# A change to a kernel

A Trainium2 kernel in raw Bass. Each change is traced through the code before it is run; then its result is given, and at the end why.

## The inputs

From the reference program:

~~~python
D_MODEL = 1024
BATCH = 1
SEQ = 512
DEPTH = 1
DEC_BATCH = 8
DEC_SEQ = 4
PAST_LEN = 2048
PAGE_SIZE = 128
DN_HEADS = 8
DN_HEAD_DIM = 128
DN_WIDTH = DN_HEADS * DN_HEAD_DIM
CONV_W = 4
DN_CONV_CH = 3 * DN_WIDTH
DN_CHUNK = 64
NSA_HEADS = 16
NSA_KV_HEADS = 2
NSA_GROUP = NSA_HEADS // NSA_KV_HEADS
NSA_HEAD_DIM = 64
NSA_WIDTH = NSA_HEADS * NSA_HEAD_DIM
NSA_KV_WIDTH = NSA_KV_HEADS * NSA_HEAD_DIM
CMP_BLOCK = 32
CMP_STRIDE = 16
CMP_RATIO = CMP_BLOCK // CMP_STRIDE
SLC_BLOCK = 64
N_SELECT = 16
WINDOW = 512
Q_BLOCK = 64
N_EXPERTS = 64
TOP_K = 6
N_GROUPS = 8
TOPK_GROUPS = 4
D_EXPERT = 256
D_SHARED = 256
ROUTED_SCALE = 2.5
MOE_BLOCK = 128
D_IN_PROJ = 4 * DN_WIDTH + 2 * DN_HEADS + NSA_WIDTH + 6 * NSA_KV_WIDTH + 3 * NSA_HEADS + 2 * D_MODEL
DEEPNORM_ALPHA = (2.0 * DEPTH) ** 0.25
DEEPNORM_BETA = (8.0 * DEPTH) ** -0.25
LN_EPS = 1e-5
RMS_EPS = 1e-6
NEG = -1e30
FORCE_BONUS = 1e6
F32 = jnp.float32
kernel_name = 'hybrid_gdn_nsa_moe_deepnorm_step'
~~~

The reference program's inputs, by name, type and shape:

~~~text
x_prompt: float32 [1, 512, 1024]
x_sample: float32 [8, 4, 1024]
cache_cmp_kv: float32 [1, 160, 128, 2, 2, 64]
cache_slc_kv: float32 [1, 160, 128, 2, 2, 64]
cache_win_kv: float32 [1, 8, 512, 2, 2, 64]
state_delta_S: float32 [1, 8, 8, 128, 128]
state_delta_conv: float32 [1, 8, 3, 3072]
page_table: int32 [8, 16]
w_in: float32 [1, 1024, 8000]
dn_conv_w: float32 [1, 4, 3072]
dn_A_log: float32 [1, 8]
dn_dt_bias: float32 [1, 8]
dn_norm_w: float32 [1, 128]
nsa_cmp_w1: float32 [1, 2, 2048, 64]
nsa_cmp_pos: float32 [1, 2, 32, 64]
nsa_cmp_w2: float32 [1, 2, 64, 64]
w_out: float32 [1, 1024, 1024]
ln1_g: float32 [1, 1024]
ln1_b: float32 [1, 1024]
w_router: float32 [1, 1024, 64]
b_router: float32 [1, 64]
w_exp_gate: float32 [1, 64, 1024, 256]
w_exp_up: float32 [1, 64, 1024, 256]
w_exp_down: float32 [1, 64, 256, 1024]
w_sh_gate: float32 [1, 1024, 256]
w_sh_up: float32 [1, 1024, 256]
w_sh_down: float32 [1, 256, 1024]
ln2_g: float32 [1, 1024]
ln2_b: float32 [1, 1024]
~~~

## The kernel

This version passes the check below. Parts that the changes do not touch are left out, as marked.

~~~python
from contextlib import ExitStack
import numpy as np
import concourse.bass as bass
from concourse import mybir
D = 1024
NP_TOK = 512
NB, NT = 8, 4
NS_TOK = NB * NT
NTOK = NP_TOK + NS_TOK
PAST, PAGE, NPOOL = 2048, 128, 160
NPG = PAST // PAGE
H, DH = 8, 128
CH = 3 * H * DH
QH, KVH, G, HD = 16, 2, 8, 64
# ... lines 15 to 44 left out
SLOPES = [2.0 ** (-(j + 1) / 2.0) for j in range(QH)]
def shape_constants():
# ... lines 47 to 64 left out
    slope = (2.0 ** (-8.0 * np.arange(1, QH + 1, dtype=f) / QH)).astype(f)
# ... lines 66 to 73 left out
    c["cmp_bias"] = bias.transpose(1, 0, 2, 3).reshape(P, 4 * QH * NCMP_P).astype(f)
    c["cmp_any"] = ok.any(-1).T.astype(f)
    row = np.arange(P)
    rb, rh, rt, rg = row // 64, row // 32 % 2, row // 8 % 4, row % 8
    rs, rq = slope[rh * 8 + rg][:, None], (PAST + rt)[:, None]
    col = np.arange(PAST)
    key = col // 256 * 256 + col % P * 2 + col // P % 2
    c["cmp_bias_s"] = (-8.0 * rs * (rq - c_end[None, :]).astype(f)).astype(f)
    c["slc_bias_s"] = (-8.0 * rs * (rq - key[None, :]).astype(f)).astype(f)
    wk = PAST - WIN + np.arange(WIN)
# ... lines 84 to 92 left out
    c["row_head"] = (np.arange(3 * QH)[None, :] // 3 == (rh * 8 + rg)[:, None]).astype(f)
    c["key_block"] = np.where(np.arange(32)[:, None] == key[None, :] // 64, 0x3F80, 0).astype(np.uint16)
# ... lines 95 to 120 left out
    away = np.broadcast_to(away, (P, 4, QH, 2, 4))
    c["aug_table"] = (-sl[None, None, :, None, None] * away.astype(f)).reshape(P, QH * 32).astype(f)
# ... lines 123 to 127 left out
def build(nc, io):
# ... lines 129 to 133 left out
    with ctx:
        def sb(name, shape, dt=fp32):
# ... lines 136 to 169 left out
        arena = sb("arena", [P, ARENA])
# ... lines 171 to 223 left out
        wq8 = b(NB, 2, NT)
        vo8 = b(2, NS_TOK)
        vn = b(NTILE, P)
        S = [b(P), b(P)]
        Sb = b(NB, P)
        Sn = b(NB, P)
        assert a.at <= b.at
        oT = b(NTOK)
        sgz = b(2, NTOK)
        cg = b(3, 27)
        assert b.at <= ARENA - RING * D, b.at
        q = Carve()
        qA = q(QH, NP_TOK)
        assert q.at == MGB
        mgB = q(8, NTOK)
        gt = q(NTILE, QH * 3)
        kcT_s = q(NB, NCMP_S)
        vc_s = q(NB, P)
        kcT_p = q(2, 32)
        vc_p = q(P)
        knT = q(2, NS_TOK)
        QD = q(NB, 64)
        low = q.at
        q.at = low
        pos_rows = q(2, P)
        W2 = q(2, HD)
        gk = q(2, 2 * NCMP_S)
        gv = q(2, 2 * NCMP_S)
        part = q(4, NCMP_S)
        hsum = q(4, NCMP_S)
        cbias = q(2)
        pair_row = q(1)
        W1 = q(2, 8, P)
        ring = q(GRING, 512)
        assert q.at <= ARENA - RING * D
        kvT_p = q(16, 2, 34).rearrange("p (s c) h x -> p s c h x", s=2)
        kvT = [q(8, 2, 256), xT.rearrange("p k n -> p (k n)")[:, 0:8 * 512].rearrange("p (q h x) -> p q h x", q=8, h=2)]
        tail = ARENA - 1300
        few = tail - 1267
        assert q.at <= tail
        q.at = tail
        dist = q(NP_TOK)
        aug_table = q(4, QH * 2, 4)
        tri_cap = q(2, P)
        key_slope = q(QH)
        cmp_any = q(4)
        assert q.at <= ARENA, q.at
        q.at = low
        KA = q(4, NP_TOK)
        hbias = q(4, NP_TOK)
        PcT = q(4, NP_TOK)
        aug = [q(4, P), q(4, P)]
        neg_max = q(4, QH * 2)
        sums = q(4, QH * 2)
        lsum = q(4, QH * 2)
        lgt = q(4, QH * 3)
        cst = [q(QH) for _ in range(4)]
        sc_p = [q(2, NP_TOK), q(2, NP_TOK)]
        KB = xT.rearrange("p k n -> p (k n)")[:, 0:4 * NP_TOK].rearrange("p (a n) -> p a n", a=4)
        PTp = [q(2, 5 * 512)]
        at = q.at
        PTp.append(q(2, 5 * 512))
        assert q.at <= few, (q.at, few)
        q.at = at
        sc_c = q(4, QH, 32)
        assert q.at <= at + 5 * 1024
        cmp_bias = ring[:, 12:16].rearrange("p g c -> p (g c)")[:, 0:4 * QH * NCMP_P].rearrange("p (t h c) -> p t h c", t=4, h=QH)
        bf16 = mybir.dt.bfloat16
# ... lines 292 to 301 stand in the diff
        win_bias_s = q(WIN)
        cmp_bias_s = q(NCMP_S)
        cover = q(NBLK)
        forced = q(NBLK)
        kv_rows = q(2)
        row_tok = q(4, P)
        row_head = q(3 * QH)
        assert q.at <= tail, (q.at, tail)
        q.at = tail
        key_block = q(PAST // 2).bitcast(bf16)
        new_bias_s = q(4, NS_TOK)
        group = q(P)
        assert q.at <= ARENA, q.at
        pages_at = lambda v: v.rearrange("p (g c) -> p g c", c=512)
        early = arena[:, 8192 + 8 * NTOK + NTILE * QH * 3:][:, 0:4 * 512]
        halves = [pages_at(early), split]
        seq_rows = [[lowbuf[:, g] for g in range(8)],
                    [pages_at(flat[1][:, 4096:8192])[:, g] for g in range(8)],
                    [flat[0][:, (2304, 0)[g // 4] + g % 4 * 512:][:, 0:512] for g in range(8)],
                    [pages_at(flat[1][:, 0:4096])[:, g] for g in range(8)],
                    [pages_at(win_raw.rearrange("p a t c -> p (a t c)"))[:, g] for g in range(8)],
                    [halves[g // 4][:, g % 4] for g in range(8)]]
        seq_rows += seq_rows[0:2]
        spare = Carve()
        spare.at = 0
        spare_flat = kvt.rearrange("p t c -> p (t c)")
        def sp_(*shape):
            n = width(shape)
            ap = spare_flat[:, spare.at:spare.at + n]
            spare.at += n
            assert spare.at <= NTILE * KVW, spare.at
            return shaped(ap, shape)
        PTs = sp_(17, P)
        acc = sp_(4, HD)
        hts = sp_(8, NS_TOK)
        kept_t = sp_(4 * P // 2).bitcast(bf16)
        kept = sp_(2, NBLK)
        sel = sp_(3, NBLK)
        imp = sp_(NBLK)
        gate = sp_(4, 3)
        kvg = sp_(4, 3, 2)
        low_s = sp_(2, 5)
        neg_s = sp_(2)
        sum_s = sp_(2)
        inv_s = sp_(2)
        kr = sp_(2, 2)
        m8s = sp_(8)
        assert spare.at <= 4 * KVW
        NPRJ = 16 - EARLY
        STATS = [(h, h + 2) for h in range(0, QH, 2)]
        STEPS = 4 * QH
        issued = lambda hd: 10 + 6 * hd if hd < 3 else 4 * hd + 16
        AT_STATS = [issued(2 * g) for g in range(len(STATS))]
        LOGS_AT = [-1, 0, 2] + [2 * g - 3 for g in range(3, len(STATS))]
        STATS_AT = [-1, 1, 3] + [2 * g - 2 for g in range(3, len(STATS))]
# ... lines 357 to 363 stand in the diff
        SCORE_CHUNKS = {-1: 1, 0: 5, 1: 2}
        score_end = [sum(SCORE_CHUNKS[br] for _, br in SAMPLE_JOBS[:j + 1]) for j in range(NJOB)]
        keys_end, acc_end, kept_end, weights_end = {}, {}, {}, {}
        turns = 1
        for j in range(NJOB + 2):
            if j < NJOB:
                turns += TILES[SAMPLE_JOBS[j][1]] // 2
                keys_end[j] = turns
            if j >= 2 and SAMPLE_JOBS[j - 2][1] == 0:
                turns += 1
                acc_end[SAMPLE_JOBS[j - 2][0]] = turns
            if 3 <= j < NJOB + 3 and SAMPLE_JOBS[j - 3][1] < 0:
                turns += 1
                kept_end[SAMPLE_JOBS[j - 3][0]] = turns
            if 1 <= j <= NJOB:
                turns += TILES[SAMPLE_JOBS[j - 1][1]] // 4 + 1
                weights_end[j - 1] = turns
        d = Carve()
        d.at = KD * NTOK
        x1 = d(NTILE, D)
        lnw = d(4, D)
        Rb = d(NTILE * 9 * NE // 2).bitcast(bf16).rearrange("p (t c e) -> p t c e", t=NTILE, c=9)
        pos = d(NTILE, NE)
        lists = d(2 * P + NE + 1)
        slots, slots_half, room, far = lists[:, 0:P], lists[:, P:2 * P], lists[:, 2 * P:2 * P + NE], lists[:, 2 * P + NE:]
        bnst = d(2, 6)
        lnst = d(4)
        vals = d(6, 3)
        keep_d = d.at
        wout = [v[:, 0:KD // 2 * D].rearrange("p (k n) -> p k n", n=D) for v in flat]
        wr = d(KD, NE)
        brow = d(NE)
        before8 = d(G, G)
        onehot_at = keep_d
        assert d.at == keep_d + NTILE * P
        tokens = d(NTILE, 3)
        routing = d(2 * NE + 2)
        x1p = [d(D), d(D)]
        v8 = d(NTILE, 8)
        cnt = d(NTILE)
        shgu = d(KD, 2 * DE)
        shd = d(2, D)
        shs = [[d(DE) for _ in range(3)] for _ in range(2)]
        loads_end = d.at
        spare.at = 2 * D
        rt = [sp_(NTILE, NE) for _ in range(3)]
        runs = [sp_(NTILE, 32 + NE) for _ in range(2)]
        d.at = 0
        mask2 = d(NTILE, 2, NE)
        rest = mask2
        maskg = d(NTILE, 2, NE)
        maskgT = d(NTILE, P)
        value = d(NTILE, 2, NE)
        gr = [d(NTILE, G, G) for _ in range(2)]
        gs = d(NTILE, G)
        top1, top2, tied = d(NTILE * G), d(NTILE * G), d(NTILE * G)
        key = d(NE)
        perm = d(NE)
        ranks = d(2)
        assert d.at <= KD * NTOK
        d.at = ARENA - 2 * (KD * 2 * DE + 2 * D)
        assert loads_end <= d.at, (loads_end, d.at)
        wgu = [d(2, KD, DE), d(2, KD, DE), xT.rearrange("p k n -> p (k n)")[:, 0:KD * 2 * DE].rearrange("p (a k n) -> p a k n", a=2, k=KD)]
        wde = [d(2, D), d(2, D), spare_flat[:, 0:2 * D].rearrange("p (k n) -> p k n", k=2)]
        d.at = onehot_at
        onehot = [d(NTILE * P // 2).bitcast(bf16).rearrange("p (t s) -> p t s", t=NTILE) for _ in range(2)]
        d.at = loads_end - 6 * DE - 2 * D - KD * 2 * DE
        xg = x1p + [d(D)]
# ... lines 432 to 1234 left out
        gate_ready = sem("gate_ready")
        at_banked = sem("at_banked")
        at_max = sem("at_max")
        at_exp = sem("at_exp")
        lsum_ready = sem("lsum_ready")
        aug_ready = sem("aug_ready")
        aug_banked = sem("aug_banked")
        aug_saved = sem("aug_saved")
        px_banked = sem("px_banked")
        px_capped = sem("px_capped")
        px_done = sem("px_done")
        vals_banked = sem("vals_banked")
        acc_used = sem("acc_used")
        slc_in = [sem(f"slc_in{n}") for n in range(NB)]
        win_in = [sem(f"win_in{n}") for n in range(4)]
        late_in = sem("late_in")
        wout_in = sem("wout_in")
        gates_banked = sem("gates_banked")
        kvg_ready = sem("kvg_ready")
        tr_banked = sem("tr_banked")
        tr_saved = sem("tr_saved")
        sc_banked = sem("sc_banked")
        sd_max = sem("sd_max")
        sd_exp = sem("sd_exp")
        od_banked = sem("od_banked")
        od_saved = sem("od_saved")
        imp_banked = sem("imp_banked")
        imp_saved = sem("imp_saved")
        grp_banked = sem("grp_banked")
        sel_ready = sem("sel_ready")
        of_ready = sem("of_ready")
        page_in = [sem(f"page_in{i}") for i in range(GRING)]
        block_ctx = ExitStack()
        block = block_ctx.enter_context(nc.Block())
        @block.sync
        def _(sp):
            w = io["w_in"][0].rearrange("(k p) n -> p k n", p=P)
            pages = io["page_table"].rearrange("(o b) p -> o (b p)", o=1)
            sp.dma_start(page_all[:, :], pages.to_broadcast([P, NB * NPG])).then_inc(ids_in, 16)
            sp.dma_start(page_ids[0:1, :], pages).then_inc(ids_in, 16)
            sp.dma_start(pair_row, io["pair_row"]).then_inc(ids_in, 16)
            for n in range(LEAD, NPRJ):
                if n >= RING:
                    sp.wait_ge(prj_banked, n - RING + 1)
                c0 = COL_NQ + n * P
                slot = (5 * H + EARLY + n) % RING
                sp.dma_start(wh[slot], w[:, :, c0:c0 + P]).then_inc(wh_in[slot], 16)
            for s in range(2):
                for r in range(2):
                    sp.dma_start(W1[:, s, :, r * HD:r * HD + HD],
                                 io["nsa_cmp_w1"][0, s, r * 1024:r * 1024 + 1024].rearrange("(c q) e -> q c e", q=P)).then_inc(w1_in, 16)
            sp.dma_start(pos_rows[0:16], io["nsa_cmp_pos"][0].rearrange("s (c b) d -> c s (b d)", b=2)).then_inc(c2_in, 16)
            sp.dma_start(W2[0:64], io["nsa_cmp_w2"][0].rearrange("s e f -> e s f")).then_inc(c2_in, 16)
            sp.wait_ge(prj_banked, NPRJ)
            sp.wait_ge(prj_saved, NPRJ)
            sp.dma_start(dist, io["dist"]).then_inc(early_in, 16)
            sp.dma_start(aug_table, io["aug_table"].rearrange("p (t a j) -> p t a j", t=4, j=4)).then_inc(early_in, 16)
            sp.dma_start(tri_cap, io["tri_cap"].rearrange("p (a n) -> p a n", a=2)).then_inc(early_in, 16)
            sp.dma_start(key_slope, io["key_slope"]).then_inc(early_in, 16)
            sp.dma_start(cmp_any, io["cmp_any"]).then_inc(early_in, 16)
            sp.wait_ge(tp_banked, 24)
            sp.dma_start(cmp_bias, io["cmp_bias"].rearrange("p (t h c) -> p t h c", t=4, h=QH)).then_inc(cb_in, 16)
            sp.wait_ge(cmpo_saved, 2 + 8)
            sp.dma_start(KA[64:128], io["aug_rows"].rearrange("r (n m) -> r n m", n=4)).then_inc(att_in, 16)
            for dst, name in ((win_bias_s, "win_bias_s"), (cmp_bias_s, "cmp_bias_s"), (cover[0:NCMP_S], "cover"), (forced, "forced"),
                              (kv_rows, "kv_rows"), (row_head, "row_head")):
                sp.dma_start(dst, io[name]).then_inc(dec_in, 16)
            sp.dma_start(row_tok[0:NS_TOK], io["row_tok"].rearrange("p (a n) -> p a n", a=4)).then_inc(dec_in, 16)
            win_pool = io["cache_win_kv"][0].rearrange("b (t p) s h d -> b p t (s h d)", p=P)
# ... lines 1304 to 1316 stand in the diff
            sp.wait_ge(od_banked, SAMPLE_JOBS.index((1, 0)) + 1)
            for n in range(2):
                sp.dma_start(wout[n], io["w_out"][0].rearrange("(n k p) e -> n p k e", n=2, p=P)[n]).then_inc(wout_in, 16)
            sp.wait_ge(wout_in, 32)
        @block.tensor
        def _(pe):
            mm, tr = nc.tensor.matmul, nc.tensor.transpose
            for n in range(NPRJ):
                slot = (5 * H + EARLY + n) % RING
                if n >= LEAD:
                    pe.wait_ge(wh_in[slot], 16 * ((n - LEAD) // RING + 1))
                if n >= 2:
                    pe.wait_ge(prj_saved, n - 1)
                for half in range(2):
                    for k in range(KD):
                        last = mm(banks[2 * (n % 2) + half][:, 0:HALF], wh[slot][:, k, :],
                                  xT[:, k, half * HALF:(half + 1) * HALF], start=(k == 0), stop=(k == KD - 1))
                last.then_inc(prj_banked, 1)
            pe.wait_ge(prj_saved, NPRJ)
            def turn_block(n):
                f, j = divmod(n, 4)
                if n >= 2:
                    pe.wait_ge(tp_saved_a, n - 1)
                    pe.wait_ge(tp_saved_v, n - 1)
                for g in range(4):
                    group = 16 * (f // 2) + 4 * j + g
                    if f % 2 == 0:
                        pe.wait_ge(page_in[group % GRING], 16 * (group // GRING + 1))
                    for b in range(2):
                        c0 = b * 256 + f % 2 * P
                        last = tr(banks[2 * (n % 2) + g // 2][:, g % 2 * 256 + b * P:g % 2 * 256 + b * P + P],
                                  ring[:, (group + 8) % GRING, c0:c0 + P], ident[:, :])
                last.then_inc(tp_banked, 1)
            def hidden(f, j):
                s = f % 2
                for c in range(2 * j, 2 * j + 2):
                    last = mm(banks[4 + s], W1[:, s, c, :], kvT[s][:, c].rearrange("p h x -> p (h x)"), start=(c == 0), stop=(c == 7))
                if j == 3:
                    last.then_inc(hid_banked, 1)
            def second(f):
                i, s = divmod(f, 2)
                pe.wait_ge(gelu_done, f + 2)
                pe.wait_ge(cmpo_saved, f + 1)
                for h in range(2):
                    half = slice(h * 64, h * 64 + 64)
                    if s == 0:
                        last = mm(banks[6][half, 0:2 * NCMP_S], W2[0:64, 0], gk[0:64, h], start=True, stop=True)
                    else:
                        for b2 in range(2):
                            last = mm(banks[7][0:NCMP_S, b2 * P + h * 64:b2 * P + h * 64 + 64], gv[0:64, h, b2 * NCMP_S:(b2 + 1) * NCMP_S], W2[0:64, 1],
                                      start=True, stop=True)
                last.then_inc(cmpo_banked, 1)
            pe.wait_ge(c2_in, 16 * 2)
            for s in range(2):
                for t in range(4):
                    last = tr(banks[4 + s][:, t * P:t * P + P], kvt[:, t, s * P:s * P + P], ident[:, :])
            for s in range(2):
                last = tr(banks[6][:, s * 16:s * 16 + 16], pos_rows[0:16, s, :], ident[0:16, 0:16])
            last.then_inc(own_banked, 1)
            turn_block(0)
            turn_block(1)
            pe.wait_ge(own_saved, 1)
            pe.wait_ge(own_saved_v, 1)
            pe.wait_ge(w1_in, 16 * 4)
            for s in range(2):
                for c in range(8):
                    last = mm(banks[4 + s][:, 0:68], W1[:, s, c, :], kvT_p[:, s, c].rearrange("p h x -> p (h x)"), start=(c == 0), stop=(c == 7))
                last.then_inc(hid_banked, 1)
# ... lines 1385 to 1407 left out
            def cmp_scores(t):
                if t >= 2:
                    pe.wait_ge(cs_taken, t - 1)
                for hd in range(QH):
# ... lines 1412 to 1423 left out
            def scores(i):
                if i >= STEPS:
                    return
                n, t, br = i // 8, 3 - i % 8 // 2, i % 2
                if i >= 2:
                    pe.wait_ge(at_max, 2 * (i - 1))
                if i in AT_STATS:
                    pe.wait_ge(aug_saved, STATS[AT_STATS.index(i)][1])
# ... lines 1432 to 1436 left out
            def turn_stats(g):
                pe.wait_ge(aug_ready, g + 1)
                pe.wait_ge(at_max, 2 * (min(AT_STATS[g], STEPS) - 1))
# ... lines 1440 to 1442 left out
            def keys_by_queries(hd, part):
# ... lines 1444 to 1447 left out
                else:
                    pe.wait_ge(aug_saved, 2)
                    pe.wait_ge(att_in, 16)
                    pe.wait_ge(cs_taken, 4)
                if part == 0:
                    pe.wait_ge(aug_saved, hd + 1)
# ... lines 1454 to 1456 left out
                last.then_inc(px_banked, 1)
            def values(p, br):
# ... lines 1459 to 1469 left out
                if br == 1:
# ... lines 1471 to 1474 left out
                    last.then_inc(vals_banked, 1)
# ... lines 1476 to 1488 left out
            for hd in range(QH):
# ... lines 1490 to 1520 left out
            def tile_of(job, b2, j):
                pair, br = SAMPLE_JOBS[job]
# ... lines 1523 to 1525 left out
            def keys_turned(job):
                pair, br = SAMPLE_JOBS[job]
                for b2 in range(2):
                    if br == 0:
                        pe.wait_ge(slc_in[2 * pair + b2], 16 * 8)
                    elif br == 1:
                        pe.wait_ge(win_in[pair], 32)
# ... lines 1533 to 1537 left out
            def acc_turned(job):
                pe.wait_ge(od_saved, job + 1)
                bank = turn_bank()
                tr(bank[0:HD, 0:P], acc[:, SAMPLE_JOBS[job][0]], ident[:, :]).then_inc(tr_banked, 1)
            def kept_turned(job):
                pair = SAMPLE_JOBS[job][0]
# ... lines 1544 to 1546 left out
            def weights_turned(job):
                br = SAMPLE_JOBS[job][1]
# ... lines 1549 to 1561 left out
            def job_scores(job):
                pair, br = SAMPLE_JOBS[job]
# ... lines 1564 to 1567 left out
                if br == 0 and pair == 0:
                    pe.wait_ge(tr_saved, kept_end[3])
                    pe.wait_ge(late_in, 16 * 4)
                for c in range(max(TILES[br] // 4, 1)):
                    for b2 in range(2):
# ... lines 1573 to 1575 left out
                        else:
                            last = mm(banks[c][half, :], QD[:, 2 * pair + b2], KTs[:, b2, c * 512:c * 512 + 512], start=True, stop=(br == 1))
                    if br == 0:
                        last = mm(banks[c], kept_t[0:32, pair * P:pair * P + P], key_block[0:32, c * 512:c * 512 + 512], start=False, stop=True)
# ... lines 1580 to 1585 left out
            def group_scores(job):
                pair = SAMPLE_JOBS[job][0]
                pe.wait_ge(late_in, 16 * 4)
# ... lines 1589 to 1592 left out
            def job_values(job):
                pair, br = SAMPLE_JOBS[job]
# ... lines 1595 to 1609 left out
            def block_scores(job):
                pe.wait_ge(imp_saved, SAMPLE_JOBS[job][0])
                mm(banks[3][:, 0:NBLK], PTs[0:NCMP_S, 16], cover[0:NCMP_S], start=True, stop=True).then_inc(imp_banked, 1)
            pe.wait_ge(at_max, 2 * 64)
            pe.wait_ge(aug_saved, 16)
# ... lines 1615 to 1628 left out
            for j in range(NJOB + 2):
                if j < NJOB:
                    keys_turned(j)
                if j >= 2 and SAMPLE_JOBS[j - 2][1] == 0:
                    acc_turned(j - 2)
                if j >= 3 and SAMPLE_JOBS[j - 3][1] < 0:
# ... lines 1635 to 1639 left out
                if 2 <= j and SAMPLE_JOBS[j - 2][1] < 0:
                    group_scores(j - 2)
                if 1 <= j <= NJOB:
                    job_values(j - 1)
                    if SAMPLE_JOBS[j - 1][1] < 0:
                        block_scores(j - 1)
        @block.scalar
        def _(sc):
# ... lines 1648 to 1746 left out
            def exps(i):
                if i >= STEPS:
# ... lines 1749 to 1751 left out
                sc.wait_ge(at_max, 2 * (i + 1))
# ... lines 1753 to 1761 left out
            def weights(hd, part):
                x = 5 * hd + part
                sc.wait_ge(px_capped, x + 1)
                if part == 0 and hd >= 4 and hd % 2 == 0:
                    sc.wait_ge(vals_banked, hd // 2 - 1)
# ... lines 1767 to 1778 left out
            for hd in range(QH):
# ... lines 1780 to 1808 left out
            def keys_saved(job):
                br = SAMPLE_JOBS[job][1]
# ... lines 1811 to 1814 left out
                for b2 in range(2):
                    for c0 in range(0, TILES[br] * P, 512):
                        actv(KTs[:, b2, c0:c0 + 512], turned_bank(), ACT.Copy).then_inc(tr_saved, 1)
            def acc_saved(job):
                pair = SAMPLE_JOBS[job][0]
                src = turned_bank()
                for e in range(2):
                    for b2 in range(2):
                        c0 = pair * 8 + b2 * 4
                        last = actv(hts[e * 64:e * 64 + 64, :, c0:c0 + 4].rearrange("p (k g) t -> p k g t", k=2),
                                    src[0:HD, b2 * 64:b2 * 64 + 64].rearrange("p (k t g e) -> p e k g t", k=2, t=4, e=2)[:, e], ACT.Copy)
                last.then_inc(tr_saved, 1)
            def kept_saved(job):
                pair = SAMPLE_JOBS[job][0]
                actv(kept_t[0:32, pair * P:pair * P + P], turned_bank()[0:32, 0:P], ACT.Copy).then_inc(tr_saved, 1)
            def weights_saved(job):
                pair, br = SAMPLE_JOBS[job]
                sc.wait_ge(od_banked, job)
                sc.wait_ge(imp_banked, len([j for j in CMP_JOBS if j < job]))
                for g in range(TILES[br] // 4):
                    actv(PTs[:, 4 * g:4 * g + 4], turned_bank().rearrange("p (k n) -> p k n", n=P), ACT.Copy).then_inc(tr_saved, 1)
                n = NCMP_S if br < 0 else NS_TOK
                actv(PTs[0:n, 16], turned_bank()[0:n, 0:P], ACT.Copy).then_inc(tr_saved, 1)
            def job_exp(job):
                br = SAMPLE_JOBS[job][1]
                n = NCMP_S if br < 0 else TILES[br] * P + NS_TOK
                b = job % 2
                sc.wait_ge(sd_max, job + 1)
                actv(Ss[b][:, 0:n], Ss[b][:, 0:n], ACT.Exp, scale=-1.0, bias=neg_s[:, b:b + 1], accum_out=sum_s[:, b:b + 1]).then_inc(sd_exp, 1)
            sc.wait_ge(vals_banked, 8)
            actv(knT, turned_bank()[:, 0:2 * NS_TOK].rearrange("p (b n) -> p b n", b=2), ACT.Copy).then_inc(tr_saved, 1)
            for j in range(NJOB + 2):
                if j < NJOB:
                    keys_saved(j)
                if j >= 2 and SAMPLE_JOBS[j - 2][1] == 0:
                    acc_saved(j - 2)
                if j >= 3 and SAMPLE_JOBS[j - 3][1] < 0:
                    kept_saved(j - 3)
                if 1 <= j <= NJOB:
                    weights_saved(j - 1)
                if j < NJOB:
                    job_exp(j)
        @block.gpsimd
        def _(pool):
            step = Steps(pool, pool_step)
            step(nc.gpsimd.memset(QD, 0.0), q_zeroed)
            step(nc.gpsimd.memset(gk[0:64, 0, 0:64], 0.0))
            step(nc.gpsimd.memset(gv[0:64, :, 0:P], 0.0), q_zeroed)
            pair_pool = io["cache_cmp_kv"][0].rearrange("n (j b) s h d -> (n j) (b s h d)", b=2)
            pool.wait_ge(pair_ids_ready, 1)
            pool.wait_ge(prj_banked, NPRJ - RING)
            for g in range(NGRP):
                if g >= GRING:
                    pool.wait_ge(tp_banked, 8 * ((g - GRING) // 16) + 5 + (g - GRING) % 16 // 4)
                pool.sem_inc(gather_turns, 1)
                nc.gpsimd.indirect_dma_start(out=ring[:, (g + 8) % GRING], out_offset=None, in_=pair_pool,
                                             in_offset=bass.IndirectOffsetOnAxis(ap=pair_ids[:, g:g + 1], axis=0),
                                             bounds_check=NPOOL * 64 - 1, oob_is_err=False).then_inc(page_in[g % GRING], 16)
            slc_pool = io["cache_slc_kv"][0].rearrange("n (j b) s h d -> (n j) (b s h d)", b=2)
            def page_pair(seq, g):
                nc.gpsimd.indirect_dma_start(out=seq_rows[seq][g], out_offset=None, in_=slc_pool,
                                             in_offset=bass.IndirectOffsetOnAxis(ap=pair_ids[:, seq * 8 + g:seq * 8 + g + 1], axis=0),
                                             bounds_check=NPOOL * 64 - 1, oob_is_err=False).then_inc(slc_in[seq], 16)
            pool.wait_ge(cmpo_saved, 2 + 8)
            nc.gpsimd.memset(sc_c[:, :, :, NCMP_P:32], 0.0).then_inc(cs_zeroed, 1)
            pool.wait_ge(early_in, 16 * 5)
            for hd in range(QH):
                if hd == 2:
                    for g in range(2):
                        nc.gpsimd.memset(aug[g], 0.0).then_inc(aug_zeroed, 1)
                if hd >= 4:
                    pool.wait_ge(at_max, 16 * ((hd - 4) // 2 + 1))
# ... lines 1887 to 1903 stand in the diff
            pool.wait_ge(od_banked, SAMPLE_JOBS.index((3, 1)) + 1)
            for g in range(8):
                page_pair(4, g)
            pool.wait_ge(od_banked, SAMPLE_JOBS.index((0, 0)) + 1)
            for q_ in (6, 7):
                for g in range(8):
                    page_pair(q_, g)
        @block.vector
        def _(dve):
            step = Steps(dve, dve_step)
            V = nc.vector
            dve.wait_ge(ids_in, 48)
            for half in range(2):
                rows = slice(64 * half, 64 * half + 64)
                every = page_all[rows, :].rearrange("p (g e) -> p g e", e=2)[:, :, half]
                last = V.tensor_scalar(pair_ids[rows, :], every, 64.0, pair_row[rows, 0:1], ALU.mult, ALU.add)
                if half == 0:
                    step(last)
            step(last, pair_ids_ready)
            V.memset(qA[64:128].rearrange("p (n e) m -> p n e m", e=2)[:, :, 1], 0.0).then_inc(rows_zeroed, 1)
            dve.wait_ge(own_banked, 1)
            for s in range(2):
                src = banks[4 + s].rearrange("p (n b) -> p n b", b=2)
                for b in range(2):
                    last = V.tensor_copy(kvT_p[b * 64:b * 64 + 64, s, :, 1, 0:32].rearrange("p q x -> p x q"),
                                         src[64:128, :, b].rearrange("p (x q) -> p x q", q=8))
            last.then_inc(own_saved_v, 1)
            def turned(n):
                f, j = divmod(n, 4)
                dve.wait_ge(tp_banked, n + 1)
                if f >= 2:
                    dve.wait_ge(hid_banked, f + 1)
                src = psum[:, n % 2 * 1024:n % 2 * 1024 + 1024].rearrange("p (g b n) -> p g b n", b=2, n=P)
                for b in range(2):
                    dst = kvT[f % 2][b * 64:b * 64 + 64, :, 1, j * 64:j * 64 + 64].rearrange("p q (g x) -> p g x q", g=4)
                    last = V.tensor_copy(dst, src[64:128, :, b].rearrange("p g (x q) -> p g x q", q=8))
                last.then_inc(tp_saved_v, 1)
            def add_halves(s, width, w, count):
                k = 4 if w == NCMP_S else 2
                dve.wait_ge(half_moved, count)
                V.tensor_tensor(hsum[0:64, 0:k, 0:w], banks[4 + s][0:64, 0:k * width].rearrange("p (a n) -> p a n", n=width)[:, :, 0:w],
                                part[0:64, 0:k, 0:w], ALU.add).then_inc(half_added, 1)
            for n in range(2):
                turned(n)
            add_halves(0, 34, 33, 1)
            dve.wait_ge(bias_saved, 2)
            add_halves(1, 34, 33, 2)
            for n in range(2, 4):
                turned(n)
            dve.wait_ge(gt_tanh, 1)
            step(V.tensor_scalar(mgB, mgB, 1.0, 0.5, ALU.add, ALU.mult))
            step(V.tensor_scalar(gt[:, 0:4], gt[:, 0:4], 1.0, 0.5, ALU.add, ALU.mult))
            step(V.tensor_scalar(gt[0:NS_TOK, 4], gt[0:NS_TOK, 4], 1.0, 0.5, ALU.add, ALU.mult), gt_ready)
            for f in range(8):
                if f < 7:
                    for j in range(4):
                        turned(4 * f + 4 + j)
                dve.wait_ge(gelu_done, f + 1)
                add_halves(f % 2, P, NCMP_S, f + 3)
            dve.wait_ge(cmpo_banked, 1 + 8)
            for br in range(2):
                dve.wait_ge(kt_banked, br + 1)
                V.tensor_copy(KA[0:64, 2 * br + 1], banks[br][64:128, :])
                V.tensor_copy(KB[64:128, 2 * br + 1], banks[br][64:128, :]).then_inc(kt_saved_v, 1)
            g4 = gt.rearrange("p t (h b) -> p t h b", b=3)
            dve.wait_ge(cmpo_saved, 2 + 8)
            dve.wait_ge(early_in, 16 * 5)
            dve.wait_ge(cs_zeroed, 1)
            dve.wait_ge(cb_in, 16)
            step(V.tensor_scalar(lgt, gt[:, 0:4], 1e-38, None, ALU.max), gate_ready)
            wide = lambda v: v.rearrange("p (h o) -> p h o", o=1).to_broadcast([P, QH, NCMP_P])
# ... lines 1975 to 1993 left out
            def maxima(i):
                if i >= STEPS:
# ... lines 1996 to 2002 left out
                for e in range(2):
                    hd = 2 * n + e
                    c = hd * 2 + br
                    V.tensor_tensor_reduce(out=sc_p[i % 2][:, e, 0:w], in0=banks[2 * (i % 2) + e][:, 0:w],
                                           in1=hbias[:, hd % 4, NP_TOK - w:], scale=-0.125, scalar=3e38, op0=ALU.add, op1=ALU.min,
                                           accum_out=neg_max[:, t, c:c + 1]).then_inc(at_max, 1)
# ... lines 2009 to 2022 left out
            def stats_turned(g):
                dve.wait_ge(aug_banked, g + 1)
                dve.wait_ge(rows_zeroed, 1)
                for hd in range(*STATS[g]):
                    r = (hd - STATS[g][0]) * 32
                    V.tensor_copy(qA[64:72, hd], banks[1][r:r + 8, :]).then_inc(aug_saved, 1)
            def cap(hd, part):
                x = 5 * hd + part
                dve.wait_ge(px_banked, x + 1)
# ... lines 2032 to 2037 left out
            def merge(p):
                dve.wait_ge(vals_banked, p + 1)
# ... lines 2040 to 2050 left out
            for t in range(4):
                every = aug_table[:, t].rearrange("p (h b) j -> p h b j", b=2)
                lg = lgt[:, t].rearrange("p (h b o) -> p h b o", b=3, o=1)[:, :, 1:3].to_broadcast([P, QH, 2, 4])
# ... lines 2054 to 2061 left out
            for hd in range(QH):
# ... lines 2063 to 2079 left out
                    cmp_max(2)
                if hd == 1:
                    cmp_share(2)
                cap(hd, 3)
                for i in due(hd, 2):
                    maxima(i)
                if hd < 2:
                    cmp_share(2 * hd + 1)
                cap(hd, 4)
                if hd >= 2 and hd % 2 == 0:
                    merge(hd // 2 - 1)
            merge(7)
            def job_max(job):
                pair, br = SAMPLE_JOBS[job]
                b = job % 2
                if job >= 2:
                    dve.wait_ge(tr_banked, weights_end[job - 2])
                done = score_end[job] - SCORE_CHUNKS[br]
                if br < 0:
                    dve.wait_ge(sc_banked, done + 1)
                    V.tensor_tensor_reduce(out=Ss[b][:, 0:NCMP_S], in0=banks[0][:, 0:NCMP_S], in1=cmp_bias_s, scale=-0.125, scalar=3e38,
                                           op0=ALU.add, op1=ALU.min, accum_out=neg_s[:, b:b + 1]).then_inc(sd_max, 1)
                    return
                bias = (slc_bias_s, win_bias_s)[br]
                nc_ = TILES[br] // 4
                for c in range(nc_ + 1):
                    dve.wait_ge(sc_banked, done + c + 1)
                    cs = slice(c * 512, c * 512 + (512 if c < nc_ else NS_TOK))
                    src, in1 = (banks[c], bias[:, cs]) if c < nc_ else (banks[7][:, 0:NS_TOK], new_bias_s[:, pair])
                    last = V.tensor_tensor_reduce(out=Ss[b][:, cs], in0=src, in1=in1, scale=-0.125, scalar=3e38,
                                                  op0=ALU.add, op1=ALU.min, accum_out=low_s[:, b, c:c + 1])
                step(last)
                V.tensor_reduce(neg_s[:, b:b + 1], low_s[:, b, 0:nc_ + 1], AX.X, ALU.min).then_inc(sd_max, 1)
            def top_blocks(job):
                pair = SAMPLE_JOBS[job][0]
                dve.wait_ge(grp_banked, pair + 1)
                if pair >= 2:
                    dve.wait_ge(tr_banked, kept_end[pair - 2])
                step(V.tensor_tensor(sel[:, 1], banks[2][:, 0:NBLK], forced, ALU.add))
                step(V.max(m8s, sel[:, 1]))
                step(V.match_replace(sel[:, 2], m8s, sel[:, 1], -3e38))
                step(V.max(m8s, sel[:, 2]))
                step(V.match_replace(sel[:, 1], m8s, sel[:, 2], -3e38))
                V.tensor_scalar(kept[:, pair % 2], sel[:, 1], -1e37, -2.0 ** 100, ALU.is_gt, ALU.mult).then_inc(sel_ready, 1)
            def combine(job):
                pair, br = SAMPLE_JOBS[job]
                b = job % 2
                dve.wait_ge(sd_exp, job + 1)
                step(V.reciprocal(inv_s[:, b:b + 1], sum_s[:, b:b + 1]))
                step(V.tensor_scalar(kr[:, b], kvg[:, pair, br + 1], inv_s[:, b:b + 1], None, ALU.mult))
                dve.wait_ge(od_banked, job + 1)
                if br < 0:
                    step(V.tensor_scalar(acc[:, pair], banks[6][:, 0:HD], kr[:, b, 0:1], None, ALU.mult))
                else:
                    step(V.scalar_tensor_tensor(acc[:, pair], banks[6][:, 0:HD], kr[:, b, 0:1], acc[:, pair], ALU.mult, ALU.add))
                step(V.scalar_tensor_tensor(acc[:, pair], banks[6][:, HD:P], kr[:, b, 1:2], acc[:, pair], ALU.mult, ALU.add), od_saved)
            def block_share(job):
                b = job % 2
                dve.wait_ge(imp_banked, SAMPLE_JOBS[job][0] + 1)
                V.tensor_scalar(imp, banks[3][:, 0:NBLK], inv_s[:, b:b + 1], None, ALU.mult).then_inc(imp_saved, 1)
            dve.wait_ge(gates_banked, 1)
            dve.wait_ge(dec_in, 16 * 7)
            g3 = Ss[0][:, 0:4 * 3 * QH].rearrange("p (a c) -> p a c", a=4)
            step(V.tensor_tensor(g3, banks[7][:, 256:256 + 4 * 48].rearrange("p (a c) -> p a c", a=4),
                                 row_head.rearrange("p (o c) -> p o c", o=1).to_broadcast([P, 4, 3 * QH]), ALU.mult))
            step(V.tensor_reduce(gate, g3.rearrange("p a (h b) -> p a b h", b=3), AX.X, ALU.add))
            for kv in range(2):
                last = V.tensor_scalar(kvg[:, :, :, kv], gate, kv_rows[:, kv:kv + 1], None, ALU.mult)
            step(last, kvg_ready)
            for j in range(NJOB + 2):
                if j < NJOB:
                    if j == 2:
                        dve.wait_ge(late_in, 16 * 4)
                    job_max(j)
                if j >= 2 and SAMPLE_JOBS[j - 2][1] < 0:
                    top_blocks(j - 2)
                if 1 <= j <= NJOB:
                    combine(j - 1)
                    if SAMPLE_JOBS[j - 1][1] < 0:
                        block_share(j - 1)
            dve.wait_ge(tr_saved, acc_end[3])
            step(V.tensor_tensor(mgB[:, :, NP_TOK:], hts, mgB[:, :, NP_TOK:], ALU.mult))
            step(V.tensor_tensor(hT[:, :, NP_TOK:], hT[:, :, NP_TOK:], mgB[:, :, NP_TOK:], ALU.add), of_ready)
        block_ctx.close()
        end_block()
        dve_step = sem("dve_step")
        d_in = sem("d_in")
        r_in = sem("r_in")
        sh_in = sem("sh_in")
        first_in = sem("first_in")
        o_banked = sem("o_banked")
        res_ready = sem("res_ready")
        var_ready = sem("var_ready")
        std_ready = sem("std_ready")
        x1_ready = sem("x1_ready")
        x1p_ready = sem("x1p_ready")
        x1_out = [sem("x1_out0"), sem("x1_out1")]
        x1t_banked = sem("x1t_banked")
        x1t_ready = sem("x1t_ready")
        lg_banked = sem("lg_banked")
        lg_saved = sem("lg_saved")
        sc_exp = sem("sc_exp")
        runs_zeroed = sem("runs_zeroed")
        mask_ready = sem("mask_ready")
        maskg_ready = sem("maskg_ready")
        maskg_banked = sem("maskg_banked")
        maskg_saved = sem("maskg_saved")
        cnt_banked = sem("cnt_banked")
        perm_ready = sem("perm_ready")
        perm_banked = sem("perm_banked")
        pos_banked = sem("pos_banked")
        parts_ready = sem("parts_ready")
        onehot_ready = sem("onehot_ready")
        list_banked = sem("list_banked")
        vals_ready = sem("vals_ready")
        list_ready = sem("list_ready")
        pool_turns = sem("pool_turns")
        xg_in = sem("xg_in")
        s_gu_banked = sem("s_gu_banked")
        s_sg_ready = sem("s_sg_ready")
        s_h_ready = sem("s_h_ready")
        s_ht_banked = sem("s_ht_banked")
        s_ht_saved = sem("s_ht_saved")
        s_y_banked = sem("s_y_banked")
        s_y_added = sem("s_y_added")
        block_ctx = ExitStack()
        block = block_ctx.enter_context(nc.Block())
        AHEAD = 2
        @block.sync
        def _(sp):
            sp.dma_start(x1[:, 0:4, :], io["x_prompt"][0].rearrange("(t p) d -> p t d", p=P)).then_inc(d_in, 16)
            sp.dma_start(x1[0:NS_TOK, 4, :], io["x_sample"].rearrange("b t d -> (b t) d")).then_inc(d_in, 16)
            for n, name in enumerate(("ln1_g", "ln1_b", "ln2_g", "ln2_b")):
                sp.dma_start(lnw[:, n], io[name].to_broadcast([P, D])).then_inc(d_in, 16)
            sp.dma_start(wr, io["w_router"][0].rearrange("(k p) n -> p k n", p=P)).then_inc(r_in, 16)
            sp.dma_start(brow, io["b_router"].to_broadcast([P, NE])).then_inc(r_in, 16)
            sp.dma_start(before8, io["before8"].rearrange("p (a b) -> p a b", a=G)).then_inc(r_in, 16)
            sp.dma_start(tokens, io["tokens"].rearrange("p (t c) -> p t c", c=3)).then_inc(r_in, 16)
            sp.dma_start(routing, io["routing"]).then_inc(r_in, 16)
            sp.dma_start(lists, io["lists"]).then_inc(r_in, 16)
            sp.dma_start(shgu[:, :, 0:DE], io["w_sh_gate"][0].rearrange("(k p) n -> p k n", p=P)).then_inc(sh_in, 16)
            sp.dma_start(shgu[:, :, DE:], io["w_sh_up"][0].rearrange("(k p) n -> p k n", p=P)).then_inc(sh_in, 16)
            sp.dma_start(shd, io["w_sh_down"][0].rearrange("(k p) n -> p k n", p=P)).then_inc(sh_in, 16)
# ... lines 2223 to 2811 left out
        def for_each_expert(eng, expert, before=None):
# ... lines 2813 to 3010 left out
    arrays, io = {}, {}
# ... lines 3012 to 3015 left out
        io[name] = nc.dram_tensor(f"in_{name}", v.shape, mybir.dt.from_np(v.dtype), kind="ExternalInput").ap()
    for i, shape in enumerate(OUTS):
# ... lines 3018 to 3021 left out
~~~

## The check

Each version is built for the chip and then run in the instruction-level simulator with its race detector on. The run must end, and the outputs must be finite and agree with the reference within bounds. A version can fail by a data race, a semaphore race, a deadlock, NaN or inf, wrong values, a read of memory that it has not written, or a refusal by the build. The simulator fills memory that was never written with NaN and refuses most reads of bytes that still belong to an earlier tile.

## Change 1, to the kernel above

~~~diff
--- before.py
+++ after.py
@@ -292,10 +292,10 @@
         flat = [v.rearrange("p k n -> p (k n)") for v in (xT, qA)]
         q.at = low
         lowbuf = q(8, 512)
+        KTs = q(2, PAST)
+        slc_bias_s = q(PAST)
         win_raw = q(2, 8, 256)
-        KTs = q(2, PAST)
         Ss = [q(PAST + NS_TOK), q(PAST + NS_TOK)]
-        slc_bias_s = q(PAST)
         split = q(4, 512)
         assert q.at <= few, (q.at, few)
         q.at = few
@@ -357,7 +357,7 @@
         def due(hd, slot):
             b, n = issued(hd), issued(hd + 1) - issued(hd)
             return range(b + slot * (n // 3), b + (n if slot == 2 else (slot + 1) * (n // 3)))
-        SAMPLE_JOBS = [(0, -1), (1, -1), (0, 1), (2, -1), (1, 1), (3, -1), (2, 1), (3, 1), (0, 0), (1, 0), (2, 0), (3, 0)]
+        SAMPLE_JOBS = [(0, -1), (0, 1), (1, -1), (2, -1), (1, 1), (3, -1), (2, 1), (3, 1), (0, 0), (1, 0), (2, 0), (3, 0)]
         NJOB = len(SAMPLE_JOBS)
         CMP_JOBS = [j for j in range(NJOB) if SAMPLE_JOBS[j][1] < 0]
         TILES = {-1: 0, 0: 16, 1: 4}
@@ -1304,13 +1304,16 @@
             def recent_rows(pair):
                 for b2 in range(2):
                     sp.dma_start(win_raw[:, pair % 2, 4 * b2:4 * b2 + 4, :], win_pool[2 * pair + b2]).then_inc(win_in[pair], 16)
+            sp.wait_ge(at_max, 2 * STEPS)
+            sp.wait_ge(aug_saved, QH)
+            sp.dma_start(key_block[0:32], io["key_block"].bitcast(bf16)).then_inc(late_in, 16)
+            sp.wait_ge(vals_banked, 7)
+            recent_rows(0)
+            sp.dma_start(slc_bias_s, io["slc_bias_s"]).then_inc(late_in, 16)
+            recent_rows(1)
             sp.wait_ge(vals_banked, 8)
-            recent_rows(0)
             sp.dma_start(new_bias_s, io["new_bias_s"].rearrange("p (a k) -> p a k", a=4)).then_inc(late_in, 16)
             sp.dma_start(group, io["group"]).then_inc(late_in, 16)
-            recent_rows(1)
-            sp.dma_start(key_block[0:32], io["key_block"].bitcast(bf16)).then_inc(late_in, 16)
-            sp.dma_start(slc_bias_s, io["slc_bias_s"]).then_inc(late_in, 16)
             for pair in range(2, 4):
                 sp.wait_ge(od_banked, SAMPLE_JOBS.index((pair - 2, 1)) + 1)
                 recent_rows(pair)
@@ -1887,17 +1890,19 @@
                 step(nc.gpsimd.tensor_scalar(hbias[:, hd % 4], dist, -8.0 * SLOPES[hd], None, ALU.mult), hb_ready)
                 if 4 <= hd < 8:
                     page_pair(2, hd - 4)
+            pool.wait_ge(px_banked, 5 * 8)
+            for g in range(8):
+                page_pair(3, g)
             pool.wait_ge(at_max, 2 * STEPS)
             for g in range(4, 8):
                 page_pair(2, g)
-            pool.wait_ge(px_banked, 80)
+            for g in range(4, 8):
+                page_pair(0, g)
             for g in range(8):
+                pool.wait_ge(px_banked, 5 * (9 + g))
                 page_pair(1, g)
-            pool.wait_ge(vals_banked, 8)
-            pool.wait_ge(win_in[0], 32)
-            for q_ in (0, 3):
-                for g in range(8):
-                    page_pair(q_, g)
+            for g in range(4):
+                page_pair(0, g)
             pool.wait_ge(od_banked, max(CMP_JOBS) + 1)
             for g in range(8):
                 page_pair(5, g)
~~~

### Trace

1. The hunks, in order.
 - Arena carve: `KTs` and `slc_bias_s` move ahead of `win_raw`; `Ss` follows, and `split` keeps its place.
 - `SAMPLE_JOBS`: (0, 1) moves from job 2 to job 1, and (1, -1) from job 1 to job 2.
 - Sync queue: `key_block` loads after `at_max` 128 and `aug_saved` 16. `recent_rows(0)`, `slc_bias_s` and `recent_rows(1)` load after `vals_banked` 7. `new_bias_s` and `group` load after `vals_banked` 8.
 - Pool queue: `page_pair(3)` goes after `px_banked` 40, rows 4..7 of sequence 0 after `at_max` 128, sequence 1 after `px_banked` 5*(9+g), and rows 0..3 of sequence 0 last. The waits on `vals_banked` 8 and `win_in[0]` 32 are gone.

2. Carve, in words relative to `low`. The prompt phase has KA 0..2048, hbias 2048..4096, PcT 4096..6144, aug 6144..7168, small statistics 7168..7808, sc_p 7808..9856, PTp[0] 9856..14976, PTp[1] 14976..20096. The new sample phase has lowbuf 0..4096, KTs 4096..8192, slc_bias_s 8192..10240, win_raw 10240..14336, Ss 14336..18496, split 18496..20544. The total is a permutation of the old one, so the end does not move and the space assert is unaffected.

3. Is PTp[0] free at `vals_banked` 7? The weights wait `pool`-independently: `sc.wait_ge(vals_banked, hd // 2 - 1)` at even hd >= 4, so pair 2 waits for pair 0. That is a double buffer by pair; the index line itself is left out. Seven increments finish pairs 0..6, and pair 7 then holds PTp[1], from 14976. win_raw ends at 14336, so both `recent_rows` land inside PTp[0]. That closes on the buffer parity.

4. Does `slc_bias_s` at 8192..10240 hit a live sc_p? `maxima` writes sc_p and ACT's exps read it, feeding sums, lsum and the aug rows. The sync queue first passes `aug_saved` 16, which needs all eight `aug_ready` turns, so those reads lie behind it. The rest, 9856..10240, is PTp[0] again. Closed.

5. KTs over PcT, aug and the statistics: ACT writes it only after `sc.wait_ge(vals_banked, 8)`. The first window job writes 4096..4608 and 6144..6656, which are PcT and aug[0]. The last PE reads of them precede the eighth `vals_banked`. `Ss[0]`, first written by DVE as `g3`, follows `merge(7)`, which waits `vals_banked` 8, so PTp[1] has been read. No clash appears.

6. `key_block` takes the first 1024 words from `tail`: dist 512 plus aug_table 4*32*4 = 512. Pool reads dist for hbias, whose consumers raise `at_max` to 128. DVE's printed aug_table use belongs to the statistics that end at `aug_saved` 16. tri_cap starts exactly at word 1024 and is replaced by `new_bias_s` (1024..1152) and `group` (1152..1280), still after `vals_banked` 8. The early load touches no live word on the printed lines.

7. Pool gathers.
 - Sequence 3 fills qA heads 0..7. `px_banked` counts five per head, so 40 finishes head 7, and its query rows were awaited through `aug_saved`. The Trainium skill states that matmuls complete in program order, so earlier PE reads are finished as well.
 - Sequence 1 row g fills head 8+g at `px_banked` 45+5g: 45 for g=0, 60 for g=3, 80 for g=7. Each covers exactly its head, and `at_max` 128 has retired every score matmul.
 - Sequence 0 rows 4..7 are hbias, whose last reader is counted by `at_max` 128. Rows 0..3 are KA, written after 80, when the last keys-by-queries matmul is complete.
 - PE reads wait `slc_in[...]` for 128, the full count of eight gathers, so the new order among the gathers is immaterial.

8. New job order, by trips. Job 0 = (0, -1), job 1 = (0, 1), job 2 = (1, -1), job 3 = (2, -1), job 4 = (1, 1), last job 11 = (3, 0). `keys_end`, `weights_end`, `kept_end` and `score_end` are derived from the list. `recent_rows(2)` waits `od_banked` for index 1 plus 1 = 2, which finishes the reads of win_raw half 0. `combine(0)` creates `acc[:, 0]` before `combine(1)` adds to it, and `imp_saved` still counts by pair. The derived counts follow the move; constants written by hand need their own check.

9. One such constant is in DVE's final loop: `if j == 2: dve.wait_ge(late_in, 16 * 4)` followed by `job_max(j)`. `late_in` covers key_block, slc_bias_s, new_bias_s and group. Which job first reads any of them on DVE? In the old order jobs 0 and 1 have br = -1, and `job_max` returns after reading `cmp_bias_s`, a `dec_in` load. Job 2 was the first window job.

10. In the new order, at j=1, `job_max(1)` has br=1, pair 0 and nc_=1. It runs c=0 with `bias[:, cs]` = win_bias_s (covered by `dec_in` 112), then c=1 with `(banks[7][:, 0:NS_TOK], new_bias_s[:, pair])`. That is a read of `new_bias_s[:, 0]`, 32 words, one trip before DVE waits on `late_in`.

11. Could something else order the load before this read? DVE has waited `gates_banked`, `dec_in` and `sc_banked`. `sc_banked` comes from PE's `job_scores(1)`, and before it `keys_turned(1)` waits `win_in[0]` 32, a load issued before new_bias_s on the same queue. win_in[0] counts only the two loads of `recent_rows(0)`, so it proves nothing about a later load. PE's printed `late_in` waits are in `job_scores` for br == 0 with pair == 0 (job 8) and in `group_scores`, first called at j=2 for job 0, after `job_scores(1)`. ACT's printed lines have no wait on `late_in`. Lines 1564 to 1567 and 1580 to 1585 are left out; the printed ones supply no edge.

12. What does the race cost? The DMA is issued after `vals_banked` 8, while DVE goes through merge(7), the gates and job 0 before the read. It may well land in time, but no semaphore says so. If late, DVE reads tri_cap values, which are written memory and finite, so neither an unwritten read nor NaN is the natural first sign. `late_in` has four increments and only full waits of 64, so no semaphore race arises, and no wait is unsatisfiable on the printed lines.

13. Weighing: the relocated buffers and early gathers close on `vals_banked`, `px_banked`, `at_max` and `aug_saved`. The fault that remains is the unordered pair made by moving the first window job to index 1 while the DVE wait stays at `j == 2`. The DMA write of `new_bias_s` against the DVE read in `job_max(1)` is unordered on every schedule, so the race detector is expected to report it first.

Verdict before the run: it fails with a data race (chance of passing: 7 in 100).

### Result

The version failed with a data race.

~~~text
RaceCondition: Single-core race (core 0)
READ(arena) without proper synchronization with prior op WRITE(arena) that updates late_in_1 to 48, but this READ only waited on late_in_1 >= 16 since its last clear or decrement (8 increments before that are not counted). The prior op is SDMA packets on HWDGE queue of SP (qSPDynamicHW) engines 0,1,2,3,4,5,6,7,8,9,10,11,12,13,14,15 (#173 on engine 0).
Prior Instruction I-5773 :  SP DMACopy wait:S[vals_banked_1]>=8 out=[dt.float32@arena_set+38444:[[38720, 128], [1, 128]]] in=[dt.float32@in_new_bias_s_set:[[128, 128], [1, 128]]] queue=qSPDynamicHW mode=Copy oob_is_err=True cce_op=AluOpType.bypass single_packet=False ant_dge_precooked=True  update:S[late_in_1]+=16
Current Instruction I-10263 : DVE TENSOR_TENSOR_REDUCE_ADD_MIN wait:S[sc_banked_1]>=3 out=[dt.float32@arena_set+32520:[[38720, 128], [1, 32]], dt.float32@kvt_set+3184:[[4080, 128], [1, 1]]] in=[dt.float32@bank_set+3584:[[4096, 128], [1, 32]], dt.float32@arena_set+38444:[[38720, 128], [1, 32]], 300000000000000000000000000000000000000, -0.125] isa_opcode=174 verify=True op_name=TENSOR_TENSOR_REDUCE_ADD_MIN rd1_en=True subdim=0 shape=CustomDveShape.TTSS imm2=0.0 row=1 perf_max=0 stateful=False 
~~~

## Trying a fix

Steps 9 to 11 found this fault: the WRITE, `new_bias_s`, raises `late_in` to 48, whereas the DVE READ is credited with only 16. Its `sc_banked` 3 marks the second chunk of job 1. The full 64 must be awaited before `job_max(1)`, hence in trip 1.

~~~diff
--- before.py
+++ after.py
@@ -2154,5 +2154,5 @@
             for j in range(NJOB + 2):
                 if j < NJOB:
-                    if j == 2:
+                    if j == 1:
                         dve.wait_ge(late_in, 16 * 4)
                     job_max(j)
~~~

DVE then waits for all four `late_in` loads before its first read of `new_bias_s`, and later trips stay covered. The loads depend on `at_max`, `aug_saved` and `vals_banked` 8, all reached before DVE passes `merge(7)`, so no cycle arises. No count or address changes. The remaining risk is a second fault hidden by the first, in a moved buffer, an early gather or the left-out bank rotation for the new job order. Chance of passing: 84 in 100.

The patched version passed the check.

The run confirms that the wait at `j == 1` cures the fault and closes no cycle; no second fault showed, and the patched version was not run on a chip. The cause's "must" holds only while the four loads share `late_in`. What it gives up: job 1 now also waits for `key_block`, `slc_bias_s` and `group`, which DVE does not read in that job. No run tested the moved buffers or early gathers alone.

## Why change 1 failed

A wait at a fixed trip protects a buffer only if no earlier trip reads it. In the passing kernel jobs 0 and 1 were both compression jobs, which return after reading `cmp_bias_s`. The first window job was job 2, directly behind the guard.

A chip could be harmed too. The Trainium skill's DMA page says data has landed only once the full increment has arrived. A late load would leave stale bias words in the scores (not run).

The trace in hindsight. The forecast was right. Steps 9 and 10 decided it, and step 11 correctly refused to let `win_in[0]` stand for a later load. The recounted carve holds: the message's Ss offset 32520 minus 16928 puts `low` at 15592, so split, which ends 20544 words past `low`, ends at 36136 against `few` at 36153. Steps 3 to 7 rest partly on left-out readers of PTp, sc_p and the query rows. The pass of the patched version, with the same placements, supports them together, for the simulator only. Step 12's "only full waits of 64" holds for the printed waits; the message credits the read with `late_in` 16, which does not cover the load that raises it to 48. Step 12's stale tri_cap values remain not run.

To carry over. When jobs in a static order are swapped, recheck each wait keyed to a literal loop index, such as `j == 2`, against the first job that now reads the loaded buffer. A full wait on an earlier DMA of the same queue does not cover a later one.
